# A change to a kernel

A Trainium2 kernel in raw Bass. Each change is traced through the code before it is run; then its result is given, and at the end why.

## The inputs

From the reference program:

~~~python
D_MODEL = 2048
BATCH = 1
SEQ = 256
DEPTH = 1
N_MIXERS = 2
N_A_LAYERS = (DEPTH + N_MIXERS - 1) // N_MIXERS
N_B_LAYERS = DEPTH // N_MIXERS
HGRN_EXPAND = 128
HGRN_HEADS = D_MODEL // HGRN_EXPAND
HGRN_KEY_DIM = HGRN_HEADS * HGRN_EXPAND
HGRN_HEAD_V = D_MODEL // HGRN_HEADS
CHUNK = 64
CONV_WIDTH = 3
FFN_DIM = 5632
EPS = 1e-6
HEAD_DIM = 128
SB_HEADS = D_MODEL // (2 * HEAD_DIM)
GDN_HEADS = D_MODEL // (2 * HEAD_DIM)
SB_WIDTH = SB_HEADS * HEAD_DIM
GDN_WIDTH = GDN_HEADS * HEAD_DIM
D_MIX = SB_WIDTH + GDN_WIDTH
N_IN = 3 * SB_WIDTH + 4 * GDN_WIDTH + 2 * GDN_HEADS
SB_BLOCK = 128
SHORT_CONV = 4
N_MEM = 256
X_HEADS = 4
X_HEAD_DIM = 128
X_WIDTH = X_HEADS * X_HEAD_DIM
D_FF = (11 * D_MODEL) // 4
FFN_CONV = 3
_drawn_inputs = setup_inputs
def setup_inputs(seed=0):
    out = dict(first_inputs(seed))
    for name, value in second_inputs(seed + 1).items():
        if name != "x":
            out[name + "_2"] = value
    return out
def setup_inputs(seed=0):
    import zlib
    import numpy as np
    out = dict(_drawn_inputs(seed))
    spreads = {}
    factors = {'hgrn_gnorm': 3.05,
     'norm_post_mix': 3.175,
     'norm_pre_ffn': 3.008,
     'norm_post_ffn': 4.327,
     'mix_norm_2': 5.502,
     'gdn_norm_2': 8.0,
     'xattn_norm_2': 8.0,
     'mem_norm_2': 8.0,
     'ffn_norm_2': 6.218,
     'ffn_conv_bias_2': 6.364,
     'final_norm_2': 2.807}
    for name, (base, spread) in spreads.items():
        noise = np.random.default_rng([zlib.crc32(name.encode()), seed]).standard_normal(out[name].shape)
        drawn = base * np.exp(spread * noise) if base else spread * noise
        out[name] = __import__('jax').numpy.asarray(drawn.astype(out[name].dtype))
    for name, factor in factors.items():
        out[name] = (out[name] * factor).astype(out[name].dtype)
    return out
~~~

## The kernel

This version passes the check below. Parts that the changes do not touch are left out, as marked.

~~~python
from contextlib import ExitStack
import numpy as np
import concourse.bass as bass
from concourse import mybir
F32 = mybir.dt.float32
F32R = mybir.dt.float32r
U8 = mybir.dt.uint8
ALU = mybir.AluOpType
ACT = mybir.ActivationFunctionType
AXX = mybir.AxisListType.X
P = 128
T = 256
D = 2048
DT = D // P
F = 5632
FT = F // P
EPS = 1e-6
HEADS = 16
SLOTS = 4
# ... lines 20 to 32 left out
DOWN_BLOCKS = F // 512
# ... lines 34 to 38 left out
BLOCK_AT, GROUP_AT, _b, _g = {}, {}, 0, 0
for _name, _n in STREAM:
    BLOCK_AT[_name], GROUP_AT[_name] = _b, _g
# ... lines 42 to 48 left out
        self.sem, self.names, self.n = sem, names, len(names)
    def count(self, name, turn=0):
        return self.n * turn + self.names.index(name) + 2
# ... lines 52 to 55 left out
        self.sem, self.names = sem, names
    def count(self, name):
        return self.names.index(name) + 1
# ... lines 59 to 71 left out
def build(nc, xT, memT, stream, tail, vecs, gates, consts, masks, outT):
    ctx = ExitStack()
    with ctx:
        def sb(name, shape, dt=F32, stack=None):
            return (stack or ctx).enter_context(nc.sbuf_tensor(name, shape, dt))
        def sem(name):
            return ctx.enter_context(nc.semaphore(name))
        raw = sb("raw", [P, SLOTS, BLK])
        wts = sb("wts", [P, 2, SLOTS, BLK], F32R)
        whi, wlo = wts[:, 0], wts[:, 1]
# ... lines 82 to 94 left out
        with ExitStack() as st:
            memr = sb("memr", [P, DT, T], F32, st)
# ... lines 97 to 171 left out
        with ExitStack() as st:
            acts = sb("acts", [P, FT, 2 * T], F32R, st)
# ... lines 174 to 177 left out
        acc = ctx.enter_context(nc.psum_tensor("acc", [P, 4, 512], F32))
        ps = ctx.enter_context(nc.psum_tensor("ps", [P, 4, 512], F32))
        raw_in = [sem(f"raw_in{b}") for b in range(SLOTS)]
        hi_ready = sem("hi_ready")
        lo_ready = sem("lo_ready")
        blk_used = sem("blk_used")
        half_out = sem("half_out")
        evac = sem("evac")
        chunk_done = sem("chunk_done")
        chunk_out = sem("chunk_out")
        const_in, mem_in, out_done = sem("const_in"), sem("mem_in"), sem("out_done")
# ... lines 189 to 194 left out
        nV += [f"n7_{w}" for w in ("add0", "add1", "add2", "lo0", "lo1", "lo2", "lo3")]
        norm_act = Steps(sem("norm_act"), nA)
        norm_vec = Steps(sem("norm_vec"), nV)
        norm_pe = Steps(sem("norm_pe"), nP)
        act_names = {
            "n1": "h0 h1 h2 hi0 hi1 hi2 hi3 sq0 sq1 sq2 sq3 sq4 sq5 sq6 sq7 r dg rr",
# ... lines 201 to 217 stand in the diff
        hg_act = Steps(sem("hg_act"), names("ad ao"))
        hg_act_in = Steps(sem("hg_act_in"), names("sig"))
        hg_vec_in = Steps(sem("hg_vec_in"), names("g f"))
        hg_pool = Steps(sem("hg_pool"), names("k0 k1 k2 k3 k4 k5 k6"))
        hg_act_out = Steps(sem("hg_act_out"), names("osq sqh oln or"))
        hg_vec = Steps(sem("hg_vec"), names(
            "q k qb qf ks w1 lo1 up1 c0 w2 lo2 up2 c1 w3 lo3 up3 c2 w4 lo4 up4 c3 w5 "
            "lo5 up5 c4 w6 lo6 up6 c5 lo7 up7 c6"))
        hg_vec_out = Steps(sem("hg_vec_out"), names("sql og os hi lo"))
        hg_pe = Steps(sem("hg_pe"), names("diag g0 g1 g2 g3 g4 g5 g6 l128"))
# ... lines 228 to 232 left out
        gt_vec = Steps(sem("gt_vec"), names("tll half sum a sp g cum tot bgc"))
        gt_pe = Steps(sem("gt_pe"), names("both lg cum"))
        sb_act = Steps(sem("sb_act"), names("abs e l sph w hi"))
        sb_vec = Steps(sem("sb_vec"), names("zm sp spl w0 w lo"))
        sb_pe = Steps(sem("sb_pe"), names("z cs o"))
        gd_act_in = Steps(sem("gd_act_in"), names("silu sqk"))
        gd_act = Steps(sem("gd_act"), names(
            "ln r qe dt sz y1 vb kbe ktl y2 y3 y4 y5 y6 u0 nw"))
        gd_act_out = Steps(sem("gd_act_out"), names("vn osq oln or"))
        gd_vec_in = Steps(sem("gd_vec_in"), names("q0 q1 q2 q3 k0 k1 k2 k3 gbm bbm v0 v1 v2 v3"))
        gd_vec = Steps(sem("gd_vec"), names(
            "d k q Tm TT nl0 nl tt0 at0 at qd t0 t1 tt1 t2 tt2 t3 tt3 t4 tt4 t5 tt5 tt6 S"))
        gd_pool = Steps(sem("gd_pool"), names("z1 z2 z3 z4 z5 z6"))
        gd_vec_out = Steps(sem("gd_vec_out"), names("og os hi lo"))
        gd_pe = Steps(sem("gd_pe"), names(
            "ssq rows kk y0 tr y1 z1 y2 z2 y3 z3 y4 z4 y5 z5 y6 z6 uw S"))
        gd_pe_out = Steps(sem("gd_pe_out"), names("vn o os"))
        xa_act = Steps(sem("xa_act"), names("e0 e1 t0 t1 hi0 hi1"))
        xa_vec = Steps(sem("xa_vec"), names("mx0 nmx0 mx1 nmx1 rs0 p0 rs1 p1 lo0 lo1"))
# ... lines 252 to 258 left out
        def at(lap, k):
            return lap + k // SLOTS, k % SLOTS
        def round_hi(act, lap, k):
            r, b = at(lap, k)
            act.wait_ge(raw_in[b], 16 * r + 16)
            act.wait_ge(blk_used, SLOTS * r + b + 1)
            nc.scalar.activation(whi[:, b, :], raw[:, b, :], ACT.Copy).then_inc(hi_ready, 1)
        def take_lo(dve, lap, k):
            r, b = at(lap, k)
            dve.wait_ge(hi_ready, SLOTS * r + b + 1)
            nc.vector.tensor_tensor(wlo[:, b, :], raw[:, b, :], whi[:, b, :].bitcast(F32),
                                    ALU.subtract).then_inc(lo_ready, 1)
        def copy_half(act, lap, k, group, par):
            r, b = at(lap, k)
            act.wait_ge(blk_used, SLOTS * r + b + 1 + SLOTS)
            act.wait_ge(evac, group + 1)
            nc.scalar.activation(half[:, par], acc[:, 2 * par:2 * par + 2, T:2 * T],
                                 ACT.Copy).then_inc(half_out, 1)
        def evacuate(dve, dest, group, par, wide):
            dve.wait_ge(half_out, group - wide + 1)
            nc.vector.tensor_tensor(dest, acc[:, 2 * par:2 * par + 2, 0:T], half[:, par],
# ... lines 280 to 285 left out
        def evacuate_scaled(dve, dest, group, par, wide, plain, norm):
            sum_halves(dve, group, par, wide, plain)
            dve.wait_ge(NA[norm].sem, NA[norm].count("rr"))
# ... lines 289 to 292 left out
        def evacuate_tokens(dve, dest, group, par, wide, norm):
            sum_halves(dve, group, par, wide, 0)
            dve.wait_ge(NA[norm].sem, NA[norm].count("r"))
# ... lines 296 to 301 left out
        def weigh_tokens(c, b, q, src, kt, par, start, stop):
# ... lines 303 to 305 left out
            return nc.tensor.matmul(acc[:, 2 * par + c, 0:T], src[:, kt, T + c * P:T + (c + 1) * P],
                                    whi[:, b, w], start=False, stop=stop)
        def multiply(pe, lap, k, group, par, src, kb, first, last, side=None, norm=None,
                     tokens=False):
            r, b = at(lap, k)
            if kb == first:
                pe.wait_ge(evac, group + 1)
            if norm == "n7":
                pe.wait_ge(norm_vec.sem, norm_vec.count(f"n7_lo{kb}"))
            elif norm in ("n3", "n5"):
                pe.wait_ge(NV[norm].sem, NV[norm].count(f"l{kb}0"))
            elif norm is not None:
                pe.wait_ge(NV[norm].sem, NV[norm].count(f"lo{kb}"))
            pe.wait_ge(lo_ready, SLOTS * r + b + 1 + SLOTS)
            for n in range(2):
                for q in range(4):
                    kt = 4 * kb + q
                    start, stop = kt == 4 * first, kt == 4 * last + 3
                    if norm in ("n3", "n5") and n == 0 and q:
                        pe.wait_ge(NV[norm].sem, NV[norm].count(f"l{kb}{q}" if q < 3 else f"lo{kb}"))
                    if tokens:
                        mm = weigh_tokens(n, b, q, src, kt, par, start, stop)
                        continue
                    c = q * 256 + n * P
                    nc.tensor.matmul(acc[:, 2 * par + n, :], whi[:, b, c:c + P], src[:, kt, :],
                                     start=start, stop=False)
                    mm = nc.tensor.matmul(acc[:, 2 * par + n, 0:T], wlo[:, b, c:c + P],
                                          src[:, kt, 0:T], start=False, stop=stop)
                if n == 1:
                    mm.then_inc(blk_used, 1)
                if side is not None:
                    next(side, None)
        def weigh_wide(pe, lap, k, group, par, src, kts, start, stop, marks, side):
            r, b = at(lap, k)
            pe.wait_ge(lo_ready, SLOTS * r + b + 2 + SLOTS)
            if start:
                pe.wait_ge(evac, group + 1)
            for c in range(2):
                out = acc[:, 2 * par + c, :].rearrange("p (s n) -> p s n", s=2)
                for q, kt in enumerate(kts):
                    w = slice(kt % 4 * 256, (kt % 4 + 1) * 256)
                    high, low = src[:, kt, c * P:(c + 1) * P], src[:, kt, T + c * P:T + (c + 1) * P]
                    nc.tensor.matmul(out, high, whi[:, b:b + 2, w], start=start and q == 0, stop=False)
                    nc.tensor.matmul(out, high, wlo[:, b:b + 2, w], start=False, stop=False)
                    mm = nc.tensor.matmul(out, low, whi[:, b:b + 2, w], start=False,
                                          stop=stop and q == len(kts) - 1)
                    if q == len(kts) - 1 and marks:
                        if c == 1:
                            mm.then_inc(blk_used, 2)
                        elif stop:
                            mm.then_inc(chunk_done, 1)
                    if side is not None and q % 2:
                        next(side, None)
        def wide_done(eng, lap, k, name, grp, c):
            if c == 0:
                eng.wait_ge(chunk_done, WIDE_AT[name] + grp + 1)
            else:
                r, b = at(lap, k)
                eng.wait_ge(blk_used, SLOTS * r + b + 1 + SLOTS)
        def wide_product(eng, what, name, src, kbs, phase, mid, end, side=None, ready=None, held=False):
            lap = BLOCK_AT[name] // SLOTS
            first = 24 if phase else 0
            for f in range(4):
                grp = f + (4 if phase else 0)
                group = GROUP_AT[name] + grp
# ... lines 371 to 376 stand in the diff
                            if ready is not None:
                                ready(eng, kb)
                            steps = side
                            if side is None:
                                steps = slots(4, mid(f)) if i == 0 and f else None
                            weigh_wide(eng, lap, k, group, group % 2, src, range(4 * kb, 4 * kb + 4),
                                       i == 0, i + 2 == 2 * len(kbs), True, steps)
                        continue
# ... lines 385 to 392 left out
                    if held and final and f == 3:
                        continue
                    if i % 2 and side is not None:
                        next(side, None)
                    begun = k == 0 and name in ("down1", "down2", "xo")
                    begun = begun or what == "dve" and name == "hgout" and k == 30
                    if lap * SLOTS + k + AHEAD < N_BLOCKS and not begun:
# ... lines 400 to 404 left out
        def last_sum(dve, c):
            n = NORMS.index("n12")
            dve.wait_ge(NA["n12"].sem, NA["n12"].count(f"sq3{c}"))
            nc.vector.scalar_tensor_tensor(rc[:, n, c:c + 1], ss2[:, n, 0, c:c + 1], D * EPS, sst[:, n, 3, c:c + 1],
                                           ALU.add, ALU.add).then_inc(NV["n12"].sem, 1)
            dve.wait_ge(NV["n12"].sem, NV["n12"].count(f"s{c}"))
            nc.vector.reciprocal(rc[:, n, c:c + 1], rc[:, n, c:c + 1]).then_inc(NV["n12"].sem, 1)
        def last_factor(act, c):
            act.wait_ge(NV["n12"].sem, NV["n12"].count(f"c{c}"))
            nc.scalar.activation(factor("n12", c), factor("n12", c), ACT.Sqrt, scale=float(D)).then_inc(NA["n12"].sem, 1)
# ... lines 415 to 437 stand in the diff
            part = memr[:, 4 * f:4 * f + 4, c * P:(c + 1) * P]
            nc.vector.tensor_tensor(part, part, ps[:, c, 0:P].unsqueeze(1).broadcast_to([P, 4, P]),
                                    ALU.mult).then_inc(NV["n12"].sem, 1)
        def last_scalar(act):
            through = square_sums(act, "n12", "down2", x)
            def end(f, lap, k, grp, c):
                if f < 3:
                    through(f, lap, k, grp, c)
                    return
                if c == 0:
                    act.wait_ge(chunk_out, WIDE_AT["down2"] + grp + 1)
# ... lines 449 to 456 stand in the diff
            def end(f, lap, k, grp, c):
                if f == 3 and c == 0:
                    dve.wait_ge(NA["n12"].sem, NA["n12"].count("sq2"))
                    nc.vector.tensor_tensor(ss2[:, n, 0], sst[:, n, 0], sst[:, n, 1], ALU.add).then_inc(NV["n12"].sem, 1)
                    dve.wait_ge(NV["n12"].sem, NV["n12"].count("p1"))
                    nc.vector.tensor_tensor(ss2[:, n, 0], ss2[:, n, 0], sst[:, n, 2], ALU.add).then_inc(NV["n12"].sem, 1)
                through(f, lap, k, grp, c)
# ... lines 464 to 469 stand in the diff
        def skip(f, lap, k, grp, c):
            pass
        def onto(dve, name):
            def end(f, lap, k, grp, c):
                par = (GROUP_AT[name] + grp) % 2
                wide_done(dve, lap, k, name, grp, c)
                if grp >= 4:
                    dve.wait_ge(evac, GROUP_AT[name] + f + 3)
                nc.vector.tensor_tensor(x[:, f, c], x[:, f, c], acc[:, 2 * par + c, :],
                                        ALU.add).then_inc(evac if c else chunk_out, 1)
            return end
        def square(act, s, f, c, src):
            n = NORMS.index(s)
            if f:
                last = {"n1": f"sq{2 * f + c - 2}", "n4": f"sq{f - 1}{c}"}
                act.wait_ge(NA[s].sem, NA[s].count(last.get(s, f"sq{f - 1}")))
            return nc.scalar.activation(half[:, c].rearrange("p a t -> p (a t)"), src, ACT.Square,
                                        accum_out=sst[:, n, f, c:c + 1])
        def square_sums(act, s, name, src):
            def end(f, lap, k, grp, c):
                if c == 0:
                    act.wait_ge(chunk_out, WIDE_AT[name] + grp + 1)
                else:
                    act.wait_ge(evac, GROUP_AT[name] + grp + 3)
                ins = square(act, s, f, c, src[:, f, c])
                if c == 1 or s == "n2" and f == 3:
                    ins.then_inc(NA[s].sem, 1)
# ... lines 497 to 499 left out
        def total(dve, s, last="sq3"):
            n = NORMS.index(s)
            dve.wait_ge(NA[s].sem, NA[s].count(last))
            nc.vector.tensor_tensor(ss2[:, n], sst[:, n, 0:2], sst[:, n, 2:4], ALU.add).then_inc(NV[s].sem, 1)
            dve.wait_ge(NV[s].sem, NV[s].count("s2"))
            nc.vector.scalar_tensor_tensor(rc[:, n], ss2[:, n, 0], D * EPS, ss2[:, n, 1], ALU.add,
                                           ALU.add).then_inc(NV[s].sem, 1)
            dve.wait_ge(NV[s].sem, NV[s].count("s1"))
            nc.vector.reciprocal(rc[:, n], rc[:, n]).then_inc(NV[s].sem, 1)
        def root(act, s):
            act.wait_ge(NV[s].sem, NV[s].count("rc"))
            nc.scalar.activation(factor(s), factor(s), ACT.Sqrt, scale=float(D)).then_inc(NA[s].sem, 1)
        def diagonal(act, s):
            act.wait_ge(NA[s].sem, NA[s].count("r"))
            for c in range(2):
                ins = nc.scalar.activation(lnr[:, c * P:(c + 1) * P], ident, ACT.Copy, scale=factor(s, c))
            ins.then_inc(NA[s].sem, 1)
        def broadcast(pe, s, bank):
            pe.wait_ge(NA[s].sem, NA[s].count("dg"))
# ... lines 519 to 521 left out
            mm.then_inc(NP[s].sem, 1)
        def row_factor(act, s, bank):
            act.wait_ge(NP[s].sem, NP[s].count("b"))
            nc.scalar.activation(rr[:], ps[:, bank, 0:T], ACT.Copy).then_inc(NA[s].sem, 1)
        def feature_rows(kt):
            return ps[:, kt // 2 % 4, kt % 2 * T:(kt % 2 + 1) * T]
        def turn_tensor(pe, s, f, ready):
            if f >= 2:
                if s == "n12":
                    pe.wait_ge(NA[s].sem, NA[s].count(f"hi{f - 2}"))
                else:
                    pe.wait_ge(NV[s].sem, NV[s].count(f"lo{f - 2}"))
            for c in range(2):
                ready(pe, f, c)
                for j in range(4):
                    mm = nc.tensor.transpose(feature_rows(4 * f + j)[:, c * P:(c + 1) * P],
                                             x[:, f, c, j * P:(j + 1) * P], ident)
                    if s in ("n3", "n5") and c == 1 and j == 1:
                        mm.then_inc(NP[s].sem, 1)
            mm.then_inc(NP[s].sem, 1)
        def turn_scalar(act, s, f, gain, dest):
            for kt in range(4 * f, 4 * f + 4):
                if kt % 2 == 0:
                    early = kt % 4 == 0 and s in ("n3", "n5")
                    act.wait_ge(NP[s].sem, NP[s].count(f"t{f}0" if early else f"t{f}"))
                g = VEC_AT[gain] + kt
                ins = nc.scalar.activation(dest[:, kt, 0:T], feature_rows(kt), ACT.Copy, scale=vec[:, g:g + 1])
                if kt % 4 == 3 or kt % 4 == 1 and s in ("n3", "n5"):
                    ins.then_inc(NA[s].sem, 1)
# ... lines 551 to 554 left out
        def turn_vector(dve, s, f, gain):
            fine = s in ("n3", "n5")
            for kt in range(4 * f, 4 * f + 4):
                if kt % 2 == 0:
                    dve.wait_ge(NA[s].sem, NA[s].count(f"h{f}" if fine and kt % 4 == 0 else f"hi{f}"))
                ins = low_part(kt, feature_rows(kt), gain)
                if fine or kt % 4 == 3:
                    ins.then_inc(NV[s].sem, 1)
        def added(name):
            def ready(pe, f, c):
# ... lines 565 to 567 left out
                else:
                    pe.wait_ge(evac, GROUP_AT[name] + grp + 3)
            return ready
        def renewed(s):
            return lambda pe, f, c: pe.wait_ge(NV[s].sem, NV[s].count(f"x{f}{c}"))
# ... lines 573 to 588 left out
        def tail_tensor(pe, s, name):
# ... lines 590 to 592 left out
            pe.wait_ge(NV[s].sem, NV[s].count("lo2"))
# ... lines 594 to 610 left out
        def keep_first(dve):
            def end(f, lap, k, grp, c):
                par = (GROUP_AT["hgout"] + grp) % 2
                wide_done(dve, lap, k, "hgout", grp, c)
                nc.vector.tensor_copy(mt[:, f, c], acc[:, 2 * par + c, :]).then_inc(evac if c else chunk_out, 1)
            return end
        def weigh_gain(dve, f, c):
            dve.wait_ge(grow_in, 1)
            dve.wait_ge(NA["n2"].sem, NA["n2"].count("sq30" if f == 3 and c == 0 else f"sq{f}"))
            ins = nc.vector.tensor_tensor(mt[:, f, c], mt[:, f, c], gains(f), ALU.mult)
            if c or f == 3:
                ins.then_inc(NV["n2"].sem, 1)
        def keep_second(dve):
# ... lines 624 to 628 left out
            def end(f, lap, k, grp, c):
                par = (GROUP_AT["hgout"] + grp) % 2
                wide_done(dve, lap, k, "hgout", grp, c)
                dve.wait_ge(evac, GROUP_AT["hgout"] + f + 3)
# ... lines 633 to 638 left out
        def keep_weighed(dve):
            def end(f, lap, k, grp, c):
# ... lines 641 to 643 left out
                dve.wait_ge(NA["n4"].sem, NA["n4"].count(f"sq{f}{c}"))
                if c and f == 3:
                    total(dve, "n4", "sq31")
                nc.vector.tensor_tensor(mt[:, f, c], acc[:, 2 * par + c, :], gains(f), ALU.mult).then_inc(evac if c else chunk_out, 1)
            return end
        def square_product(act):
            def end(f, lap, k, grp, c):
                par = (GROUP_AT["down1"] + grp) % 2
                wide_done(act, lap, k, "down1", grp, c)
                square(act, "n4", f, c, acc[:, 2 * par + c, :]).then_inc(NA["n4"].sem, 1)
# ... lines 654 to 656 left out
        def renew(dve, s, post, f):
            dve.wait_ge(NA[post].sem, NA[post].count("r"))
            if post == "n2":
                dve.wait_ge(NV[post].sem, NV[post].count(f"g{f}"))
            else:
                dve.wait_ge(evac, GROUP_AT["down1"] + f + 3)
            for c in range(2):
                nc.vector.scalar_tensor_tensor(x[:, f, c], mt[:, f, c], factor(post, c), x[:, f, c],
                                               ALU.mult, ALU.add).then_inc(NV[s].sem, 1)
        def passage_tensor(pe, s):
            turn_tensor(pe, s, 0, renewed(s))
        def opening_tensor(pe, s):
# ... lines 669 to 672 left out
            pe.wait_ge(NV[s].sem, NV[s].count("lo2"))
            broadcast(pe, s, 0)
            yield
        def refresh_scalar(act, s, f, gain):
            act.wait_ge(NV[s].sem, NV[s].count(f"x{f}0"))
            square(act, s, f, 0, x[:, f, 0])
            if s == "n3" and f == 1:
                act.wait_ge(NV["n2"].sem, NV["n2"].count("g3"))
            turn_scalar(act, s, f, gain, hs)
            act.wait_ge(NV[s].sem, NV[s].count(f"x{f}1"))
            square(act, s, f, 1, x[:, f, 1]).then_inc(NA[s].sem, 1)
# ... lines 684 to 715 left out
        def first_high(act, f):
            act.wait_ge(x_in[f], 16)
            for t in range(4 * f, 4 * f + 4):
                g = VEC_AT["pre_mix"] + t
                ins = nc.scalar.activation(hs[:, t, 0:T], xf[:, t, :], ACT.Copy, scale=vec[:, g:g + 1])
                if f == 0 or t == 4 * f + 3:
                    ins.then_inc(NA["n1"].sem, 1)
        def first_square(act, u):
            act.wait_ge(NV["n1"].sem, NV["n1"].count(f"xc{u}"))
            square(act, "n1", u // 2, u % 2, x[:, u // 2, u % 2]).then_inc(NA["n1"].sem, 1)
        def first_low(dve, f):
            if f:
                dve.wait_ge(NA["n1"].sem, NA["n1"].count(f"hi{f}"))
            for t in range(4 * f, 4 * f + 4):
                if f == 0:
                    dve.wait_ge(NA["n1"].sem, NA["n1"].count(f"h{t}" if t < 3 else "hi0"))
                ins = low_part(t, xf[:, t, :], "pre_mix")
            ins.then_inc(NV["n1"].sem, 1)
        def first_copy(dve, u):
            dve.wait_ge(NP["n1"].sem, NP["n1"].count(f"t{u}"))
            nc.vector.tensor_copy(x[:, u // 2, u % 2], ps[:, u % 4, :]).then_inc(NV["n1"].sem, 1)
        def first_turn(pe, u):
# ... lines 738 to 740 left out
            if u >= 4:
                pe.wait_ge(NV["n1"].sem, NV["n1"].count(f"xc{u - 4}"))
# ... lines 743 to 748 left out
            mm.then_inc(NP["n1"].sem, 1)
        def first_tensor(pe):
# ... lines 751 to 760 left out
            pe.wait_ge(NV["n1"].sem, NV["n1"].count("xc4"))
# ... lines 762 to 839 left out
            pe.wait_ge(gd_vec.sem, gd_vec.count("S", 3))
# ... lines 841 to 849 left out
        def memory_vector(dve):
            yield from pause(10)
            for k, (to, at_, last) in enumerate(((0, 4, 1), (8, 12, 3), (0, 8, 3))):
                dve.wait_ge(norm_act.sem, norm_act.count(f"n7_sq{last}"))
# ... lines 854 to 868 left out
        def product(eng, what, name, dest=None, src=None, side=None, norm=None):
            lap, g0 = BLOCK_AT[name] // SLOTS, GROUP_AT[name]
            for k in range(8):
                grp, kb = divmod(k, 4)
# ... lines 873 to 930 left out
        def hg_vector(dve, turn, par, last=False):
# ... lines 932 to 991 left out
        def hg_scalar_in(act, turn, par):
            yield from pause(16)
            act.wait_ge(evac, GROUP_AT["hg"] + 5 * turn + 3 + 3)
            nc.scalar.activation(sig[:], hin[:, par, 0:4], ACT.Sigmoid).then_inc(hg_act_in.sem, 1)
        def hg_scalar(act, turn, par, last=False):
            yield from pause(4)
            act.wait_ge(hg_pe.sem, hg_pe.count("diag", turn))
# ... lines 999 to 1012 left out
        def hg_tensor(pe, turn, par, last=False):
# ... lines 1014 to 1035 left out
            for d in range(2):
                for h in range(2):
                    b0, b1 = (2 * h + d) * P, (2 * h + 1 - d) * P
# ... lines 1039 to 1044 left out
        def hg_tensor_out(pe, turn, par, last=False):
# ... lines 1046 to 1048 left out
            pe.wait_ge(evac, GROUP_AT["hg"] + 5 * turn + 4 + 3)
# ... lines 1050 to 1061 left out
        def hg_stage(eng, what, turn_expr, par, side, norm=False):
            lap, g = BLOCK_AT["hg"] // SLOTS + 5 * turn_expr, GROUP_AT["hg"] + 5 * turn_expr
            for k in range(20):
                grp, kb = divmod(k, 4)
# ... lines 1066 to 1141 left out
        def gate_vector(dve):
# ... lines 1143 to 1147 left out
            dve.wait_ge(gt_pe.sem, gt_pe.count("both"))
# ... lines 1149 to 1154 left out
            dve.wait_ge(NA["n5"].sem, NA["n5"].count("r"))
# ... lines 1156 to 1163 left out
            dve.wait_ge(gt_vec.sem, gt_vec.count("sp"))
# ... lines 1165 to 1200 left out
        def mix_stage(eng, what, first, groups, dest, side):
            for k in range(4 * groups):
                grp, kb = divmod(k, 4)
# ... lines 1204 to 1222 left out
        def sb_tensor(pe, t, par):
            yield
            pe.wait_ge(evac, GROUP_AT["mix"] + 3 * t + 2 + 3)
# ... lines 1226 to 1253 left out
        def sb_scalar(act, t, par):
# ... lines 1255 to 1262 left out
            act.wait_ge(sb_vec.sem, sb_vec.count("sp", t))
# ... lines 1264 to 1348 left out
        def gd_vector(dve, t, par):
# ... lines 1350 to 1382 left out
            dve.wait_ge(gd_pe.sem, gd_pe.count("y0", t))
# ... lines 1384 to 1394 left out
            dve.wait_ge(gd_pe.sem, gd_pe.count("S", t))
# ... lines 1396 to 1430 left out
        def gd_scalar(act, t, par):
# ... lines 1432 to 1443 left out
            act.wait_ge(evac, GROUP_AT["mix"] + 12 + 4 * t + 3 + 3)
# ... lines 1445 to 1542 left out
            pe.wait_ge(gd_vec.sem, gd_vec.count("S", t))
# ... lines 1544 to 1587 left out
        def cross_tensor(pe):
            def scores(p):
                pe.wait_ge(evac, GROUP_AT["xq"] + p + 3)
# ... lines 1591 to 1595 left out
            def weights(p):
# ... lines 1597 to 1603 left out
            def outputs(p):
                pe.wait_ge(evac, GROUP_AT["xv"] + p + 3)
# ... lines 1606 to 1634 left out
        def cross_scalar(act):
# ... lines 1636 to 1642 left out
            def weights(p):
# ... lines 1644 to 1656 left out
        def cross_vector(dve):
# ... lines 1658 to 1665 left out
            def weights(p):
# ... lines 1667 to 1691 left out
            turn_tensor(pe, "n10", 0, added("xo"))
            for f in (2, 3):
                mid = slots(4, follow_tensor(pe, "n10", "xo")(f))
                weigh_wide(pe, lap, 2 * f, g + f, f % 2, xs, range(4), True, True, True, mid)
        def mlp(eng, what, which, opening):
            name, cname = ("up1", "conv1") if which == 0 else ("up2", "conv2")
            first = 1 + which
            va, aa = mlp_vec[which], mlp_act[which]
            lap0, g0 = BLOCK_AT[name] // SLOTS, GROUP_AT[name]
            if what == "dve":
                nc.vector.memset(cin[:, :, 0:first], 0.0).then_inc(pad_set[which], 1)
                if which == 0:
                    nc.vector.memset(cin[:, :, T + 1:T + 2], 0.0).then_inc(pad_set[which], 1)
            def pass_(i, side, begun):
                lap, g = lap0 + 2 * i, g0 + 2 * i
                for k in range(8):
                    part, kb = divmod(k, 4)
# ... lines 1709 to 1720 left out
                    elif what == "dve":
# ... lines 1722 to 1727 left out
                        if kb == 3:
                            evacuate_scaled(eng, cin[:, 2 * part:2 * part + 2, first:first + T], g + part,
                                            part, (8, 24)[which], 0, ("n3", "n10")[which])
                            eng.wait_ge(evac, g + part + 3)
# ... lines 1732 to 1734 left out
                            for tap in range(3):
                                for t in range(2):
                                    y, src = cy[:, 2 * part + t, :], cin[:, 2 * part + t, tap:tap + T]
                                    col = VEC_AT[cname] + (FT * part + 2 * i + t) * 4
# ... lines 1739 to 1747 left out
                    else:
                        multiply(eng, lap, k, g + part, part, hs, kb, 0, 3, side,
                                 norm=("n3", "n10")[which] if part == 0 else None)
                if what == "dve":
# ... lines 1752 to 1755 left out
                    dst = acts[:, bass.ds(2 * i, 2), :]
# ... lines 1757 to 1764 left out
        def down_ready(which):
            def ready(pe, kb):
                if kb in (0, DOWN_BLOCKS - 1):
                    back = 1 if kb else 2
                    pe.wait_ge(mlp_vec[which].sem, mlp_vec[which].count("lo", UP_GROUPS // 2 - back))
            return ready
        def stream_block(name, p):
# ... lines 1772 to 1774 left out
            elif name in ("down1", "down2"):
                f, i = divmod(p, 2 * DOWN_BLOCKS)
                p = (2 * f + i % 2) * DOWN_BLOCKS + i // 2
# ... lines 1778 to 1781 left out
            return BLOCK_AT[name] + p
        block = ctx.enter_context(nc.Block())
        @block.sync
        def _(sp):
            gains_end = VEC_AT["conv1"]
            def load(lap, b, source):
                sp.wait_ge(lo_ready, SLOTS * lap + b + 1)
                sp.dma_start(raw[:, b, :], stream[source]).then_inc(raw_in[b], 16)
            sp.dma_start(vec[:, 0:gains_end], vecs[:, 0:gains_end]).then_inc(const_in, 16)
            for f in range(4):
                sp.dma_start(xf[:, 4 * f:4 * f + 4, :], xT[:, 4 * f:4 * f + 4, :]).then_inc(x_in[f], 16)
                load(0, f, f)
            for name, count in STREAM:
                lap = BLOCK_AT[name] // SLOTS
                if name in ("hg", "up1", "mix", "up2"):
                    first = 1 if name == "hg" else 0
                    with sp.Fori(first, count // SLOTS) as i:
                        for b in range(SLOTS):
                            load(i + lap, b, SLOTS * (i + lap) + b)
# ... lines 1801 to 1816 stand in the diff
                act.sem_inc(s.sem, 1)
            nc.scalar.preload_act_table(ACT.Sqrt)
            act.wait_ge(const_in, 16)
            first_high(act, 0)
            round_hi(act, 0, 0)
            first_high(act, 1)
            round_hi(act, 0, 1)
# ... lines 1824 to 1830 left out
            wide_product(act, "act", "down1", acts, range(DOWN_BLOCKS), 0, nothing, square_product(act), held=True)
# ... lines 1832 to 1834 left out
            product(act, "act", "xk", side=tail_scalar(act, "n8", "xattn"))
            product(act, "act", "xq")
            product(act, "act", "xv", side=cross_scalar(act))
            round_hi(act, BLOCK_AT["xo"] // SLOTS, AHEAD)
            cross_outputs_scalar(act, 1)
            wide_product(act, "act", "xo", xs, (0,), 0, follow_scalar(act, "n10", "ffn2", hs),
                         square_sums(act, "n10", "xo", x))
            mlp(act, "act", 1, tail_scalar(act, "n10", "ffn2"))
# ... lines 1843 to 1852 stand in the diff
                dve.sem_inc(s.sem, 1)
            dve.sem_inc(lo_ready, SLOTS)
            dve.sem_inc(evac, 2)
            dve.wait_ge(const_in, 16)
            first_low(dve, 0)
            take_lo(dve, 0, 0)
            first_low(dve, 1)
# ... lines 1860 to 1867 left out
            wide_product(dve, "dve", "down1", acts, range(DOWN_BLOCKS), 0, nothing, keep_weighed(dve), held=True)
            passage_vector(dve, "n5", "n4", "mix", "mix")
            nc.vector.memset(gin[:, :, :, :, 0:3], 0.0).then_inc(gpad_set, 1)
            mix_all(dve, "dve", opening_vector(dve, "n5", "n4", "mix"), gate_vector(dve), sb_vector,
                    gd_vector_in, gd_vector, memory_vector)
            product(dve, "dve", "xk", kv, side=tail_vector(dve, "n8", "xattn"))
            product(dve, "dve", "xq", xq)
            product(dve, "dve", "xv", xvn, side=cross_vector(dve))
            take_lo(dve, BLOCK_AT["xo"] // SLOTS, AHEAD)
            cross_outputs_vector(dve, 1)
# ... lines 1878 to 1886 stand in the diff
        @block.tensor
        def _(pe):
            for s in (norm_pe, hg_pe, hg_pe_out, gt_pe, sb_pe, gd_pe, gd_pe_out, xa_pe):
                pe.sem_inc(s.sem, 1)
            pe.sem_inc(blk_used, SLOTS)
            pe.wait_ge(cst_in, 16)
            first_turn(pe, 0)
# ... lines 1894 to 1897 left out
            wide_product(pe, "pe", "down1", acts, range(DOWN_BLOCKS), 0, nothing, skip, ready=down_ready(0))
            passage_tensor(pe, "n5")
            mix_all(pe, "pe", opening_tensor(pe, "n5"), gate_tensor(pe), sb_tensor, lambda *a: pause(0), gd_tensor,
                    memory_tensor)
            product(pe, "pe", "xk", src=mems, side=tail_tensor(pe, "n8", "mixout"), norm="n7")
            product(pe, "pe", "xq", src=hs, norm="n8")
            side = cross_tensor(pe)
            product(pe, "pe", "xv", src=mems, side=slots(16, side))
            cross_out(pe, side)
# ... lines 1907 to 1913 stand in the diff
            pool.sem_inc(hg_pool.sem, 1)
            pool.sem_inc(gd_pool.sem, 1)
            pool.dma_start(cst[:], consts[:, 0:4 * P].rearrange("p (a b) -> p a b", a=4)).then_inc(cst_in, 16)
            pool.wait_ge(x_in[3], 16)
            pool.dma_start(KQ[:].rearrange("p a b -> p (a b)")[:, 0:LEVELS * P], masks).then_inc(mask_in, 16)
            taps = VEC_AT["conv1"]
# ... lines 1920 to 1926 left out
            for k, (name, gain) in enumerate((("hgout", "post_mix"), ("down1", "post_ffn"))):
                pool.wait_ge(evac, GROUP_AT[name] + 2)
                g = VEC_AT[gain]
                row = memr[0:1, 0:DT // 2, :].rearrange("p a t -> p (a t)")
                with nc.allow_non_contiguous_dma("one element of a gain at a time"):
# ... lines 1932 to 1934 left out
                pool.wait_ge(lo_ready, SLOTS + BLOCK_AT[name] + (22 if k == 0 else 10))
                nc.gpsimd.partition_broadcast(grow, row).then_inc(grow_in, 1)
            pool.wait_ge(evac, GROUP_AT["down1"] + 3 + 3)
# ... lines 1938 to 1940 left out
            for t in range(4):
                if t == 3:
                    pool.wait_ge(evac, GROUP_AT["mix"] + 27 + 3)
                    pool.dma_start(memr[:], memT).then_inc(mem_in, 16)
# ... lines 1945 to 1952 left out
def tiles(a):
# ... lines 1954 to 1963 left out
def lay_out(i):
# ... lines 1965 to 1992 left out
    at = np.arange(P)
# ... lines 1994 to 2000 left out
    for lv in range(LEVELS):
        h = 64 >> lv
        low = (at // h % 2 == 0)
# ... lines 2004 to 2019 left out
    out = nc.dram_tensor("outT", (P, DT, T), F32, kind="ExternalOutput").ap()
# ... lines 2021 to 2023 left out
~~~

## The check

Each version is built for the chip and then run in the instruction-level simulator with its race detector on. The run must end, and the outputs must be finite and agree with the reference within bounds. A version can fail by a data race, a semaphore race, a deadlock, NaN or inf, wrong values, a read of memory that it has not written, or a refusal by the build. The simulator fills memory that was never written with NaN and refuses most reads of bytes that still belong to an earlier tile.

## Change 1, to the kernel above

~~~diff
--- before.py
+++ after.py
@@ -201,17 +201,17 @@
             "n2": "sq0 sq1 sq2 sq30 sq3 r", "n4": "sq00 sq01 sq10 sq11 sq20 sq21 sq30 sq31 r",
             "n3": "h0 hi0 sq0 h1 hi1 sq1 h2 hi2 sq2 h3 hi3 sq3 r dg rr", "n5": "h0 hi0 sq0 h1 hi1 sq1 h2 hi2 sq2 h3 hi3 sq3 r dg rr",
             "n8": "sq0 hi0 sq1 hi1 sq2 hi2 sq3 hi3 r dg rr", "n10": "sq0 hi0 sq1 hi1 sq2 hi2 sq3 hi3 r dg rr",
-            "n12": "sq0 hi0 sq1 hi1 sq2 hi2 sq30 r0 dg0 sq31 r1 dg1 hi30 hi31"}
+            "n12": "sq0 hi0 sq1 hi1 sq2 hi2 sq30 r0 dg0 hi30 sq31 r1 dg1 hi31"}
         vec_names = {
             "n1": "lo0 lo1 lo2 lo3 xc0 xc1 xc2 xc3 xc4 xc5 xc6 xc7 s2 s1 rc",
             "n2": "g0 g1 s2 s1 rc g2 g30 g3", "n4": "s2 s1 rc",
             "n3": "x00 x01 x10 x11 l00 l01 l02 lo0 x20 x21 l10 l11 l12 lo1 x30 x31 l20 l21 l22 lo2 l30 l31 l32 lo3 s2 s1 rc",
             "n5": "x00 x01 x10 x11 l00 l01 l02 lo0 x20 x21 l10 l11 l12 lo1 x30 x31 l20 l21 l22 lo2 l30 l31 l32 lo3 s2 s1 rc",
             "n8": "lo0 lo1 lo2 s2 s1 rc lo3", "n10": "lo0 lo1 lo2 s2 s1 rc lo3",
-            "n12": "p1 p2 s0 c0 o00 s1 c1 o01 o02 o10 o11 o12"}
+            "n12": "p1 p2 s0 c0 o00 o01 s1 c1 o02 o10 o11 o12"}
         pe_names = {
             "n1": "t0 t1 t2 t3 t4 t5 t6 t7 b", "n3": "t00 t0 t10 t1 t20 t2 t30 t3 b", "n5": "t00 t0 t10 t1 t20 t2 t30 t3 b",
-            "n8": "t0 t1 t2 t3 b", "n10": "t0 t1 t2 t3 b", "n12": "t0 t1 t2 b0 y0 b1 y1"}
+            "n8": "t0 t1 t2 t3 b", "n10": "t0 t1 t2 t3 b", "n12": "t0 t1 t2 b0 y00 y01 y02 y03 b1 y10 y11 y12 y13"}
         NA = {n: Marks(sem(f"act_{n}"), names(t)) for n, t in act_names.items()}
         NV = {n: Marks(sem(f"vec_{n}"), names(t)) for n, t in vec_names.items()}
         NP = {n: Marks(sem(f"pe_{n}"), names(t)) for n, t in pe_names.items()}
@@ -371,6 +371,8 @@
                 for i in range(2 * len(kbs)):
                     k = first + 2 * len(kbs) * f + i
                     final = i == 2 * len(kbs) - 1
+                    if what == "pe" and name == "down2" and f == 3 and i >= 18:
+                        continue
                     if what == "pe":
                         if i % 2 == 0:
                             kb = kbs[i // 2]
@@ -415,23 +417,51 @@
             act.wait_ge(NA["n12"].sem, NA["n12"].count(f"r{c}"))
             nc.scalar.activation(lnr[:, c * P:(c + 1) * P], ident, ACT.Copy,
                                  scale=factor("n12", c)).then_inc(NA["n12"].sem, 1)
+        def last_pairs(pe):
+            lap, first, (r, b) = BLOCK_AT["down2"] // SLOTS, 6 * DOWN_BLOCKS + 18, (0, 0)
+            par = (GROUP_AT["down2"] + 3) % 2
+            pairs = ((first, 9), (first + 2, 10))
+            def tiles_of(kb, c, b, terms, last):
+                out = acc[:, 2 * par + c, :].rearrange("p (s n) -> p s n", s=2)
+                for q in range(4):
+                    w, kt = slice(q * 256, (q + 1) * 256), 4 * kb + q
+                    for term in terms:
+                        t0 = (T if term == "low" else 0) + c * P
+                        weights = wlo if term == "rest" else whi
+                        mm = nc.tensor.matmul(out, acts[:, kt, t0:t0 + P], weights[:, b:b + 2, w], start=False,
+                                              stop=last and q == 3 and term == terms[-1])
+                    if c == 1 and kb == 10 and q == 0:
+                        last_products(pe, 0)
+                return mm
+            for c in range(2):
+                for k, kb in pairs:
+                    r, b = at(lap, k)
+                    if c == 0 and kb == 10:
+                        pe.wait_ge(hi_ready, SLOTS * r + b + 2)
+                        tiles_of(kb, c, b, ("high", "low"), False)
+                        pe.wait_ge(lo_ready, SLOTS * r + b + 2 + SLOTS)
+                        tiles_of(kb, c, b, ("rest",), True).then_inc(chunk_done, 1)
+                        continue
+                    if c == 0:
+                        pe.wait_ge(lo_ready, SLOTS * r + b + 2 + SLOTS)
+                    mm = tiles_of(kb, c, b, ("high", "rest", "low"), kb == 10)
+                    if c == 1:
+                        mm.then_inc(blk_used, 2)
         def last_products(pe, c):
             pe.wait_ge(NA["n12"].sem, NA["n12"].count(f"dg{c}"))
             pe.wait_ge(NA["n12"].sem, NA["n12"].count("hi2"))
             diag = lnr[:, c * P:(c + 1) * P]
             nc.tensor.matmul(ps[:, c, 0:P], ones, diag, start=True, stop=True).then_inc(NP["n12"].sem, 1)
             for j in range(4):
-                mm = nc.tensor.matmul(ps[:, 2 + c, j * P:(j + 1) * P], x[:, 3, c, j * P:(j + 1) * P], diag,
-                                      start=True, stop=True)
-            mm.then_inc(NP["n12"].sem, 1)
-        def last_copies(act, c, tiles):
-            act.wait_ge(NP["n12"].sem, NP["n12"].count(f"y{c}"))
-            for j in tiles:
+                nc.tensor.matmul(ps[:, 2 + c, j * P:(j + 1) * P], x[:, 3, c, j * P:(j + 1) * P], diag,
+                                 start=True, stop=True).then_inc(NP["n12"].sem, 1)
+        def last_copies(act, c):
+            for j in range(4):
+                act.wait_ge(NP["n12"].sem, NP["n12"].count(f"y{c}{j}"))
                 g = VEC_AT["final"] + 12 + j
                 ins = nc.scalar.activation(memr[:, 12 + j, c * P:(c + 1) * P], ps[:, 2 + c, j * P:(j + 1) * P],
                                            ACT.Copy, scale=vec[:, g:g + 1])
-            if 3 in tiles:
-                ins.then_inc(NA["n12"].sem, 1)
+            ins.then_inc(NA["n12"].sem, 1)
         def last_multiply(dve, c, f):
             dve.wait_ge(NP["n12"].sem, NP["n12"].count(f"b{c}"))
             dve.wait_ge(NA["n12"].sem, NA["n12"].count(f"hi{f}"))
@@ -449,8 +479,8 @@
                 else:
                     act.wait_ge(evac, GROUP_AT["down2"] + grp + 3)
                 square(act, "n12", f, c, x[:, f, c]).then_inc(NA["n12"].sem, 1)
-                if c == 0:
-                    last_factor(act, 0)
+                last_factor(act, c)
+                last_copies(act, c)
             return end
         def last_vector(dve):
             n, through = NORMS.index("n12"), onto(dve, "down2")
@@ -464,6 +494,8 @@
                 if f == 3 and c == 0:
                     dve.wait_ge(NV["n12"].sem, NV["n12"].count("p2"))
                     last_sum(dve, 0)
+                    last_multiply(dve, 0, 0)
+                    last_multiply(dve, 0, 1)
             return end
         def nothing(f):
             yield
@@ -1801,16 +1833,14 @@
                 else:
                     for p in range(count):
                         load(lap + p // SLOTS, p % SLOTS, stream_block(name, p))
-            for c in range(2):
-                for f in range(2):
+            for c, f in ((0, 0), (0, 1), (0, 3), (0, 2), (1, 0), (1, 1), (1, 2)):
+                if f == 3:
+                    sp.wait_ge(NA["n12"].sem, NA["n12"].count("hi30"))
+                else:
                     sp.wait_ge(NV["n12"].sem, NV["n12"].count(f"o{c}{f}"))
-                    part = memr[:, 4 * f:4 * f + 4, c * P:(c + 1) * P]
-                    sp.dma_start(outT[:, 4 * f:4 * f + 4, c * P:(c + 1) * P], part).then_inc(out_done, 16)
-            sp.wait_ge(NV["n12"].sem, NV["n12"].count("o12"))
-            sp.dma_start(outT[:, 8:12, :], memr[:, 8:12, :]).then_inc(out_done, 16)
-            sp.wait_ge(NA["n12"].sem, NA["n12"].count("hi31"))
-            sp.dma_start(outT[:, 12:16, :], memr[:, 12:16, :]).then_inc(out_done, 16)
-            sp.wait_ge(out_done, 96)
+                part = memr[:, 4 * f:4 * f + 4, c * P:(c + 1) * P]
+                sp.dma_start(outT[:, 4 * f:4 * f + 4, c * P:(c + 1) * P], part).then_inc(out_done, 16)
+            sp.wait_ge(out_done, 128)
         @block.scalar
         def _(act):
             for s in (norm_act, hg_act_in, hg_act, hg_act_out, *mlp_act, gt_act, sb_act, gd_act_in, gd_act, gd_act_out, xa_act):
@@ -1843,10 +1873,8 @@
             nc.scalar.preload_act_table(ACT.Sqrt)
             wide_product(act, "act", "down2", acts, range(DOWN_BLOCKS), 0,
                          follow_scalar(act, "n12", "final", memr), last_scalar(act))
-            last_copies(act, 0, (0, 1))
-            last_factor(act, 1)
-            last_copies(act, 0, (2, 3))
-            last_copies(act, 1, range(4))
+            act.wait_ge(NA["n12"].sem, NA["n12"].count("hi31"))
+            act.dma_start(outT[:, 12:16, P:T], memr[:, 12:16, P:T]).then_inc(out_done, 16)
         @block.vector
         def _(dve):
             for s in (norm_vec, hg_vec_in, hg_vec, hg_vec_out, *mlp_vec, gt_vec, sb_vec, gd_vec_in, gd_vec, gd_vec_out, xa_vec):
@@ -1878,9 +1906,7 @@
             wide_product(dve, "dve", "xo", xs, (0,), 0, follow_vector(dve, "n10", "ffn2"), onto(dve, "xo"))
             mlp(dve, "dve", 1, tail_vector(dve, "n10", "ffn2"))
             wide_product(dve, "dve", "down2", acts, range(DOWN_BLOCKS), 0, nothing, last_vector(dve))
-            last_multiply(dve, 0, 0)
             last_sum(dve, 1)
-            last_multiply(dve, 0, 1)
             last_multiply(dve, 0, 2)
             for f in range(3):
                 last_multiply(dve, 1, f)
@@ -1907,7 +1933,7 @@
             mlp(pe, "pe", 1, tail_tensor(pe, "n10", "xo"))
             wide_product(pe, "pe", "down2", acts, range(DOWN_BLOCKS), 0, follow_tensor(pe, "n12", "down2"), skip,
                          ready=down_ready(1))
-            last_products(pe, 0)
+            last_pairs(pe)
             last_products(pe, 1)
         @block.gpsimd
         def _(pool):
~~~

### Trace

1. The hunks, in order.
- Name lists: `n12` in NA becomes `... sq30 r0 dg0 hi30 sq31 r1 dg1 hi31`; in NV `o01` moves before `s1`; in NP `y0`/`y1` become `y00..y03`/`y10..y13`.
- `wide_product`: PE skips `down2`, f=3, i=18..21.
- New `last_pairs`: acc banks 2*par and 2*par+1, whi/wlo slots 0..3, `hi_ready`, `lo_ready`, `chunk_done`, `blk_used`. `last_products` and `last_copies` signal and wait per j on ps bank 2+c.
- `last_scalar`: factor and copies for both c inside `end`.
- `last_vector`: two multiplies inside `end` at c=0.
- SP: seven output DMAs by (c, f) and a wait for 128. ACT: one DMA of rows 12:16, columns P:T.
- DVE and PE tails: calls moved, `last_pairs` added.

2. Do the name lists match issue order? On ACT, after `hi2`: c=0 gives sq30, r0, dg0, then the copies give hi30; c=1 gives sq31, r1, dg1, hi31. This matches. On DVE: p1, p2, s0, c0, o00, o01, then s1, c1, o02, o10, o11, o12. This matches. On PE: t2 comes at f=3, i=0 through `mid`, then b0 and four y0j, then b1 and four y1j. This matches too. Each semaphore is raised by one engine.

3. Skipped blocks. DOWN_BLOCKS is 5632/512 = 11, so each f has 22 blocks and f=3 starts at k=66. i=18 is k=84, kb=9; i=20 is k=86, kb=10. `first = 6 * DOWN_BLOCKS + 18` is 84, and `pairs` is (84, 9), (86, 10). `at` gives b=0 and b=2, so `b:b+2` stays within four slots. The skip also drops `ready(eng, kb)` for kb=10, but `down_ready` already waited for the last `lo` at kb=10 in f=0. The side steps are only at i=0, so none is lost.

4. Are the products complete? For c=0, kb=9 takes high, rest, low; kb=10 takes high and low, then rest. For c=1 both pairs take all three terms. Weights use column q*256, equal to kt%4*256; the low part starts at T + c*P as in `weigh_wide`. Every matmul has `start=False`, continuing i=0..17 in the same bank. `par` equals (GROUP_AT+3)%2, the same as `group % 2`. The sum is the same.

5. Does the early read of whi have an order? `take_lo` waits for `hi_ready` at SLOTS*r+b+1 for one block, so two blocks need +2, which `pe.wait_ge(hi_ready, SLOTS * r + b + 2)` asks. wlo is read only after `lo_ready` at +2+SLOTS, where DVE preloads SLOTS. Closed.

6. Counts. `chunk_done` is raised once, after the last c=0 matmul. `blk_used` is raised by 2 twice, as before. The first release comes later, after c=0 of the second pair. A round of block 86 needs blocks to 82 used, which i=16 released, and 84..87 are the last lap, so no round waits for 84. In `tiles_of` for c=1, kb=10, `mm` is reassigned at q=1..3 after the nested call, so the mark lands on q=3.

7. Is there a cycle? PE calls `last_products(pe, 0)` after q=0 of c=1, kb=10, and waits for dg0. ACT reaches dg0 after chunk_out, sq30 and c0; DVE gives chunk_out after `chunk_done`, which PE has already issued. DVE then waits at `last_multiply(dve, 0, 0)` for b0, and ACT waits for y00; both come from that nested call. PE then finishes c=1 without needing either. DVE adds c=1, raises evac, ACT squares, DVE's `last_sum(dve, 1)` gives c1, ACT gives dg1, PE gives b1 and y1j. No cycle appears in the printed lines. The place where `wide_product` calls `end` is left out, but ACT's old wait for `chunk_out` at c=0 already required all final blocks.

8. Are x and the ps banks free at the nested call? x[:, 3, 0] is written before chunk_out, and dg0 follows it. The transposes of f=2 used ps banks 0 and 1 and are drained by hi2; those of f=1 used banks 2 and 3 and are drained by hi1. The old contents are safe.

9. Now ps bank 2 during the copies. `ps` is `[P, 4, 512]` in fp32, so `ps[:, 2 + c, :]` is 2048 bytes, exactly one bank. PE writes it in four pieces: j=0 columns 0:128, j=1 128:256, j=2 256:384, j=3 384:512. Each matmul now carries `.then_inc(NP["n12"].sem, 1)`. ACT does `act.wait_ge(..., count(f"y{c}{j}"))` and reads `ps[:, 2 + c, j * P:(j + 1) * P]`. For c=0, j=0 the wait is met when the first matmul completes. PE has no wait between j=0 and j=1, so it writes columns 128:256 of bank 2 while ACT reads columns 0:128 of bank 2, on the same 128 partitions.

10. Do disjoint columns save it? The Trainium skill's page on PSUM says any two of TensorE, ScalarE and VectorE on one bank and quadrant at once raise `PSUM_COLLISION`, disjoint columns included, and that guarding must be by bank and quadrant rather than by address. All four quadrants are shared here. Could timing keep them apart? PE proceeds straight into j=1, 2, 3 while ACT needs only y00; no semaphore makes those writes wait for ACT's read. With c=1 the same happens in bank 3.

11. Was this ordered before? The removed form put one increment on `mm` after the fourth matmul, and `last_copies` waited for that `y{c}` before any read. The early mark `t{f}0` in `turn_tensor` is different: it falls after c=1, j=1, when the bank holding kt 4f and 4f+1 is finished, and j=2, 3 write the next bank. So that passing early signal respects banks, whereas the new one splits a bank.

12. Other new overlaps. DVE reads ps bank 0 in `last_multiply` while PE writes bank 2 and later 1 and 3: different banks. `last_multiply(dve, 0, 0)` and `(0, 1)` read after b0, and PE does not write bank 0 again. The onto read of acc bank 2*par for c=0 meets PE writes in 2*par+1 only. Closed.

13. Outputs. SP sends (0,0), (0,1), (0,3), (0,2), (1,0), (1,1), (1,2), and ACT sends the missing (1,3). Eight DMAs of 16 make 128. Each waits for its writer: o marks, hi30, and hi31, which ACT itself waits for before issuing. `outT[:, 12:16, P:T]` and its memr source have equal shapes. Closed.

14. Weighing. Arithmetic, counts, names and progress all hold. The one fault is in ps banks 2 and 3: ACT reads after y{c}0..y{c}2 while PE writes later columns of the same bank, with nothing between them. Its first instance is c=0, j=0 against PE's j=1. The remaining doubt is whether the detector judges by bank or by bytes; the check's list counts bank conflicts, so a data race is forecast.

Verdict before the run: it fails with a data race (chance of passing: 27 in 100).

### Result

The version failed with a data race.

~~~text
PsumBankConflict: PSUM bank conflict (core 0): Activation READ(ps) and the earlier PE WRITE(ps) both use PSUM bank 6, partitions 0-31, and nothing orders them: the earlier instruction is PE instruction #14414 and engine Activation is only synchronized with PE instructions through #14411.
Prior Instruction I-17967 :  PE Matmult out=[dt.float32@ps_set+1408:[[2048, 128], [1, 128]]] in=[dt.float32@lnr_set:[[256, 128], [1, 128]], dt.float32@x_set+3456:[[4096, 128], [1, 128]]] start_tensor_calc=True stop_tensor_calc=True tile_size=(128, 128) tile_position=(0, 0)  update:S[pe_n12]++1
Current Instruction I-3654 : ACT Activation wait:S[pe_n12]>=5 out=[dt.float32@memr_set+3072:[[4096, 128], [1, 128]]] in=[dt.float32@ps_set+1024:[[2048, 128], [1, 128]], 0, dt.float32@vec_set+140:[[978, 128], [1, 1]], 0] func=ActivationFunctionType.Copy 
~~~

## Trying a fix

Step 9 found it: ACT waits for 5 (`y00`) and reads `ps_set+1024`, while PE #14414 writes `ps_set+1408` (j=3), ordered only through #14411. Both are bank 6. Every copy must wait for `y{c}3`; c=1 shares the slip. One wait in `last_copies` mends both.

~~~diff
--- before.py
+++ after.py
@@ -457,6 +457,6 @@
                                  start=True, stop=True).then_inc(NP["n12"].sem, 1)
         def last_copies(act, c):
+            act.wait_ge(NP["n12"].sem, NP["n12"].count(f"y{c}3"))
             for j in range(4):
-                act.wait_ge(NP["n12"].sem, NP["n12"].count(f"y{c}{j}"))
                 g = VEC_AT["final"] + 12 + j
                 ins = nc.scalar.activation(memr[:, 12 + j, c * P:(c + 1) * P], ps[:, 2 + c, j * P:(j + 1) * P],
~~~

After `y{c}3` PE has finished its writes to bank 2 + c, and it writes that bank no more, so the four copies meet no open write. No count changes. PE reaches `y03` without waiting for ACT's copies, so no cycle forms. The remaining risk is a fault the first stop hid, in the left-out placing of `end` or in the early read of `whi`; it weighs little. Chance of passing: 88 in 100.

The patched version passed the check.

The pass confirms that the bank conflict is gone and that the counts and progress hold in the simulator; the patched version was not run on a chip. The patch cures the fault. "Every copy must wait for `y{c}3`" is true only while the four products share bank 2 + c. It gives up the overlap of early copies with later matmuls of one `c`, and leaves `y{c}0` to `y{c}2` without a waiter.

## Why change 1 failed

The rule comes from the message and from the Trainium skill's page on PSUM: accesses of two engines are kept apart by bank and quadrant, whatever the columns. Before the change one mark, raised after the fourth matmul of each `c`, kept ACT's reads behind all of them.

A chip would be exposed too: that page measures TensorE writes against ScalarE reads at disjoint columns as `PSUM_COLLISION` with wrong data.

The trace in hindsight. The forecast was right. Steps 9 and 10 decided it and hold: one bank in four pieces, a mark after each, and protection by bank and not by column. Step 11 correctly names the old guard, a single increment after the fourth matmul.

One clause is false: step 14 says that the check's list counts bank conflicts, but the printed list names a data race and does not mention banks. It is the result that shows a bank conflict reported as a data race. The message names the j=3 write rather than the j=1 write of step 14; both lie after `y00` and are equally unordered.

The result settles the doubt in step 14: the detector judges by bank. Step 7 rests on the left-out place where `wide_product` calls `end`, and step 2 on the left-out `follow_tensor` for t2. The patched version keeps the rest of the change, with its mark names and its counts, so the simulator accepts what steps 2 to 8, 12 and 13 judged.

To carry over. When one completion mark after a group of matmuls is split into a mark per matmul, check whether the group shares a PSUM bank and quadrant: if it does, the reader released by an early mark must not touch that bank and quadrant while TensorE may still write there, even at other columns.
